# A change to a kernel

A Trainium2 kernel in Tile for eight cores. Each change is traced through the code before it is run; then its result is given, and at the end why.

## The inputs

From the reference program:

~~~python
D_MODEL = 1024
BATCH = 1
SEQ = 2048
DEPTH = 1
PLE_DIM = 256
GM_HEADS = 8
GM_HEAD_DIM = 64
GM_WIDTH = GM_HEADS * GM_HEAD_DIM
GM_CHUNK = 128
ML_HEADS = 4
ML_HEAD_DIM = 128
ML_WIDTH = ML_HEADS * ML_HEAD_DIM
ML_CHUNK = 128
QK_CONV = 4
FFN_CONV = 3
D_FF = 2816
D_MIX = GM_WIDTH + ML_WIDTH
IN_COLS = 2 * GM_WIDTH + 4 * ML_WIDTH + 2 * ML_HEADS
EPS = 1e-6
kernel_name = "hymba_style_gmlp_mlstm_hybrid"
_first_inputs = setup_float32
_narrow_inputs = setup_float32
~~~

The reference program's inputs, by name, type and shape, before any split over the cores:

~~~text
x: bfloat16 [1, 2048, 1024]
p: bfloat16 [1, 1, 2048, 256]
g_mix: bfloat16 [1, 1024]
w_in: bfloat16 [1, 1024, 3080]
gm_ln_g: bfloat16 [1, 512]
gm_ln_b: bfloat16 [1, 512]
gm_ws: bfloat16 [1, 8, 128, 128]
gm_bs: bfloat16 [1, 8, 128]
ml_conv_w: bfloat16 [1, 4, 1024]
ml_conv_b: bfloat16 [1, 1024]
ml_b_i: bfloat16 [1, 4]
ml_b_f: bfloat16 [1, 4]
ml_norm_g: bfloat16 [1, 512]
w_out: bfloat16 [1, 1024, 1024]
g_ffn: bfloat16 [1, 1024]
w_up: bfloat16 [1, 1024, 5632]
ffn_conv_w: bfloat16 [1, 3, 5632]
ffn_conv_b: bfloat16 [1, 5632]
w_down: bfloat16 [1, 2816, 1024]
g_ple: bfloat16 [1, 1024]
w_ple_gate: bfloat16 [1, 1024, 1024]
w_ple: bfloat16 [1, 256, 1024]
g_final: bfloat16 [1024]
~~~

## The kernel

This version passes the check below. Parts that the changes do not touch are left out, as marked.

~~~python
import math
import numpy as np
import concourse.bass as bass
from concourse import mybir
from concourse.libnrt import PhysicalAddress, get_dma_mask_from_physical, logical_to_physical_core_id
DT = mybir.dt
BF, F32, I32 = DT.bfloat16, DT.float32, DT.int32
AF = mybir.ActivationFunctionType
ALU = mybir.AluOpType
AX = mybir.AxisListType
EPS = 1e-6
T = 256
# ... lines 13 to 24 left out
def kernel(tc, ins, outs):
    nc = tc.nc
    table = nc.inline_tensor(_core_table(), name="core_table")
    with (
        tc.sbuf_pool(name="wring", bufs=1) as wp,
        tc.sbuf_pool(name="consts", bufs=1) as cp,
        tc.sbuf_pool(name="acts", bufs=1) as ap,
        tc.sbuf_pool(name="work", bufs=2) as kp,
        tc.psum_pool(name="ps", bufs=1) as pp,
    ):
        env = dict(tc=tc, nc=nc, ins=ins, outs=outs, table=table, wp=wp, cp=cp, ap=ap, kp=kp, pp=pp)
        _body(**env)
def _body(tc, nc, ins, outs, table, wp, cp, ap, kp, pp):
    V, S, G, PE = nc.vector, nc.scalar, nc.gpsimd, nc.tensor
    def mm_ps(shape, name):
# ... lines 40 to 45 stand in the diff
        y = kp.tile([128, n], I32, name=nm + "_y", tag="rs_y", bufs=2)
        xh = kp.tile([128, n], F32, name=nm + "_xh", tag="rs_xh", bufs=2)
        a = kp.tile([128, n], F32, name=nm + "_a", tag="rs_a", bufs=2)
        V.tensor_scalar(out=y[:], in0=x.bitcast(I32), scalar1=1, scalar2=None, op0=ALU.logical_shift_right)
        V.tensor_scalar(out=xh[:], in0=x, scalar1=-0.5, scalar2=None, op0=ALU.mult)
        V.tensor_scalar(out=y[:], in0=y[:], scalar1=-1.0, scalar2=float(0x5F3759DF), op0=ALU.mult, op1=ALU.add)
        yf = y[:].bitcast(F32)
        for it in range(2):
            if n == 1:
                V.scalar_tensor_tensor(out=a[:], in0=yf, scalar=xh[:], in1=yf, op0=ALU.mult, op1=ALU.mult)
            else:
                V.tensor_tensor(out=a[:], in0=yf, in1=yf, op=ALU.mult)
                V.tensor_tensor(out=a[:], in0=a[:], in1=xh[:], op=ALU.mult)
            V.scalar_tensor_tensor(out=out if it == 1 else yf, in0=a[:], scalar=1.5, in1=yf, op0=ALU.add, op1=ALU.mult)
    D = nc.sync.dma_start
    def bc_load(name, src, eng, tag=None):
        t = cp.tile([128, src.shape[-1]], BF, name=name, tag=tag or name)
        eng.dma_start(out=t[:], in_=src.partition_broadcast(128))
# ... lines 64 to 79 stand in the diff
    xf = ins["x"].rearrange("b s d -> (b s) d")
    for c in range(2):
        D(out=x[:, c, :], in_=xf[bass.ds(pid * T + 128 * c, 128), :])
    hrow = (pid * T + 2045) % 2048
    D(out=xh[0:3, :], in_=xf[bass.ds(hrow, 3), :])
    ctab = cp.tile([128, 32], F32, name="ctab")
    D(out=ctab[:], in_=table[bass.ds(pid, 1), :].rearrange("a b -> (a b)").partition_broadcast(128))
    def w_tile(name):
        return wp.tile([128, 4096], BF, name=name, tag="W", bufs=NW)
    def load_in(name, c0):
        t = w_tile(name)
        v = t[:].rearrange("p (k c) -> p k c", k=8)
# ... lines 92 to 97 stand in the diff
    wo = load_in("wo", 2560)
    wgv = load_in("wgv", 512)
    ws = cp.tile([128, 8, 128], BF, name="ws", tag="ws")
    D(out=ws[:], in_=ins["gm_ws"].rearrange("o h t s -> t (o h) s"))
    wu = load_in("wu", 0)
    lnb = bc_load("lnb", ins["gm_ln_b"][0], nc.sync)
    bsb = cp.tile([128, 4, 128], BF, name="bsb")
    bsv = ins["gm_bs"].rearrange("o (j i) t -> (o i) j t", i=2)
    for i in range(2):
        D(out=bsb[64 * i : 64 * i + 64, :, :], in_=bsv[i].partition_broadcast(64))
    idf = cp.tile([128, 128], F32, name="idf")
    G.memset(idf[:], 1.0)
    G.affine_select(out=idf[:], in_=idf[:], pattern=[[-1, 128]], compare_op=ALU.is_equal, fill=0.0, base=0, channel_multiplier=1)
    idb = cp.tile([128, 128], BF, name="idb")
    G.tensor_copy(idb[:], idf[:])
    cst = cp.tile([128, 2], F32, name="cst")
    LNS = math.log(128 ** -0.5)
    G.memset(cst[:, 0:1], LNS)
    ones4 = cp.tile([4, 256], F32, name="ones4")
    G.memset(ones4[:], 1.0)
    far = cp.tile([128, 128], BF, name="far")
    G.memset(far[:], 0.0)
    G.affine_select(out=far[:], in_=far[:], pattern=[[1, 128]], compare_op=ALU.is_ge, fill=1.0e30, base=0, channel_multiplier=-1)
    va = ap.tile([128, 2, 4, 129], BF, name="va")
    G.memset(va[:], 1.0)
    sel = cp.tile([68, 4, 128], BF, name="sel")
    split = cp.tile([68, 2, 256], BF, name="split")
    G.memset(sel[:], 0.0)
    for b in range(3):
        G.affine_select(out=sel[:], in_=sel[:], pattern=[[-1, 4], [0, 128]], compare_op=ALU.not_equal, fill=1.0, base=-32 * b, channel_multiplier=1)
    G.memset(split[:], 0.0)
    CW = 4 * 129
    ab_s = ap.tile([4, 2], F32, name="ab_s")
    ab_r = ap.tile([4, 8, 2], F32, name="ab_r")
    mine = ap.tile([128, CW], BF, name="mine")
    every = ap.tile([128, 8, CW], BF, name="every", tag="every")
    halo_s = ap.tile([128, 16], BF, name="halo_s")
    halo_r = ap.tile([128, 8, 16], BF, name="halo_r")
# ... lines 136 to 143 stand in the diff
        def sumsq(xin, ss, rows, n, nm):
            jk = kp.tile([128, 512], BF, name="%s_jk%d" % (nm, n), tag="jk", bufs=2)
            S.activation(jk[0:rows, :], xin[:, 512 * n : 512 * n + 512], AF.Square, accum_out=ss[0:rows, n : n + 1])
        def ss_tile(nm):
            return kp.tile([128, 2], F32, name=nm + "_ss", tag="ss", bufs=3)
        def inv_rms(ss, nm):
            v = kp.tile([128, 2], F32, name=nm + "_v", tag="nv", bufs=2)
            V.tensor_scalar(out=v[:, 0:1], in0=ss[:, 0:1], scalar1=1.0 / 1024, scalar2=EPS, op0=ALU.mult, op1=ALU.add)
            V.scalar_tensor_tensor(out=v[:, 1:2], in0=ss[:, 1:2], scalar=1.0 / 1024, in1=v[:, 0:1], op0=ALU.mult, op1=ALU.add)
            rs = kp.tile([128, 1], F32, name=nm + "_rs", tag="rs", bufs=3)
            rsqrt(rs[:], v[:, 1:2], 1, nm)
            return rs
        def norm_T(xin, rs, rows, gain, dst, nm):
            h = kp.tile([128, 1024], BF, name=nm + "_h", tag="h", bufs=2)
            for n in range(2):
                sl = slice(512 * n, 512 * n + 512)
                V.scalar_tensor_tensor(out=h[0:rows, sl], in0=xin[:, sl], scalar=rs[0:rows, :], in1=gain[0:rows, sl], op0=ALU.mult, op1=ALU.mult)
            for n in range(2):
                ps = tp_ps([128, 4, 128], BF, "%s_tp%d" % (nm, n))
# ... lines 163 to 174 stand in the diff
        for c in range(2):
            ss = ss_tile("n0%d" % c)
            for n in range(2):
                sumsq(x[:, c, :], ss, 128, n, "n0%d" % c)
            sss.append(ss)
        ssh = ss_tile("n0h")
# ... lines 181 to 199 stand in the diff
        gi, za, zm, lf, bt, at, mc = gt("gi"), gt("za"), gt("zm"), gt("lf"), gt("bt"), gt("at"), gt("mc")
        V.tensor_scalar(out=zm[:], in0=psg[0:4, 256:512], scalar1=bif32[:, 1:2], scalar2=0.0, op0=ALU.add, op1=ALU.min)
        V.tensor_scalar(out=za[:], in0=psg[0:4, 256:512], scalar1=bif32[:, 1:2], scalar2=0.0, op0=ALU.add, op1=ALU.max)
        V.tensor_tensor(out=za[:], in0=zm[:], in1=za[:], op=ALU.subtract)
        S.activation(za[:], za[:], AF.Exp)
        S.activation(za[:], za[:], AF.Ln, bias=1.0)
        V.tensor_scalar(out=gi[:], in0=psg[0:4, 0:256], scalar1=bif32[:, 0:1], scalar2=None, op0=ALU.add)
        V.tensor_tensor(out=lf[:], in0=zm[:], in1=za[:], op=ALU.subtract)
        V.tensor_tensor_scan(out=bt[:], data0=ones4[:], data1=lf[:], initial=0.0, op0=ALU.mult, op1=ALU.add)
        V.tensor_tensor(out=at[:], in0=gi[:], in1=bt[:], op=ALU.subtract)
        V.tensor_tensor_scan(out=mc[:], data0=at[:], data1=at[:], initial=-3.0e38, op0=ALU.max, op1=ALU.max)
        aw = gt("aw")
        V.tensor_scalar(out=aw[:], in0=at[:], scalar1=mc[:, 255:256], scalar2=None, op0=ALU.subtract)
        V.tensor_copy(ab_s[:, 0:1], mc[:, 255:256])
        V.tensor_copy(ab_s[:, 1:2], bt[:, 255:256])
        n_ab = send(ab_r[:], ab_s[:], s_ab)
        diag = ap.tile([128, 32, 128], BF, name="diag", tag="diag")
        for i in range(4):
            for j in range(4):
                n = 8 * j + 4 + i
                V.tensor_scalar(out=diag[:, n, :], in0=idb[:], scalar1=pcol[:, n : n + 1], scalar2=None, op0=ALU.mult)
        for i in range(4):
            for j in range(4):
# ... lines 223 to 228 stand in the diff
                PE.matmul(ps[:, 0:259], lhsT=w[:, k, 128 * i : 128 * i + 128], rhs=hT[:, k, :], start=(k == 0), stop=(k == 7))
            raw = kp.tile([128, 259], BF, name=nm + "_r", tag="raw", bufs=4)
            S.copy(raw[:], ps[:, 0:259])
            return raw
        def conv_mm(raw, blk, nm):
            ps = mm_ps([128, 512], nm + "_c")
            for j in range(4):
                PE.matmul(ps[:, 0:256], lhsT=diag[:, 8 * j + blk, :], rhs=raw[:, j : j + 256], start=(j == 0), stop=(j == 3))
            return ps
        def conv_act(ps, blk):
            S.activation(qkT[:, blk, :], ps[:, 0:256], AF.Silu, bias=pcol[:, 32 + blk : 33 + blk])
        def rows_mm(w, c, nm):
            ps = mm_ps([128, 512], "%s%d" % (nm, c))
            for k in range(8):
                PE.matmul(ps[:], lhsT=hT[:, k, 3 + 128 * c : 131 + 128 * c], rhs=w[:, k, :], start=(k == 0), stop=(k == 7))
            return ps
        def v_tile(c):
            ps = rows_mm(wv, c, "v")
            V.tensor_copy(va[:, c, :, 0:128], ps[:].rearrange("p (h e) -> p h e", h=4))
# ... lines 248 to 254 left out
        for i, src in enumerate((aw, at)):
# ... lines 256 to 269 left out
        for hp in range(2):
# ... lines 271 to 275 left out
        n_state = send(every[:], mine[:], s_state)
        V.tensor_scalar(out=tok[:].rearrange("p c h -> p (c h)"), in0=pst[:, 8:16], scalar1=LNS, scalar2=None, op0=ALU.add)
        cc.wait_inc(s_ab, n_ab, acquire=[ab_r[:]])
        sb = kp.tile([4, 8], F32, name="sb", bufs=1)
        V.tensor_tensor(out=sb[:], in0=ab_r[:, :, 1], in1=ctab[0:4, 0:8], op=ALU.mult)
        for j in range(6, -1, -1):
            V.tensor_tensor(out=sb[:, j : j + 1], in0=sb[:, j : j + 1], in1=sb[:, j + 1 : j + 2], op=ALU.add)
        L = kp.tile([4, 8], F32, name="L", bufs=1)
        V.tensor_tensor(out=L[:], in0=ab_r[:, :, 0], in1=sb[:], op=ALU.add)
        pneg = kp.tile([4, 8], F32, name="pneg", bufs=1)
        V.tensor_scalar(out=pneg[:], in0=ctab[0:4, 0:8], scalar1=-1.0, scalar2=1.0e30, op0=ALU.add, op1=ALU.mult)
        V.tensor_tensor(out=L[:], in0=L[:], in1=ctab[0:4, 0:8], op=ALU.mult)
        V.tensor_tensor(out=L[:], in0=L[:], in1=pneg[:], op=ALU.add)
        M0 = kp.tile([4, 1], F32, name="M0", bufs=1)
        V.tensor_reduce(out=M0[:], in_=L[:], op=ALU.max, axis=AX.X)
        V.tensor_tensor(out=M0[:], in0=M0[:], in1=sb[:, 0:1], op=ALU.max)
        V.tensor_scalar(out=L[:], in0=L[:], scalar1=M0[:], scalar2=None, op0=ALU.subtract)
        mt, iw, nf, rem = gt("mt"), gt("iw"), gt("nf"), gt("rem")
        mid = kp.tile([4, 256], BF, name="mid", bufs=1)
        V.tensor_scalar(out=mt[:], in0=mc[:], scalar1=M0[:], scalar2=None, op0=ALU.max)
        V.tensor_tensor(out=nf[:], in0=bt[:], in1=mt[:], op=ALU.add)
        V.tensor_copy(split[0:4, 0, :], mt[:])
        V.tensor_tensor(out=rem[:], in0=mt[:], in1=split[0:4, 0, :], op=ALU.subtract)
# ... lines 299 to 316 stand in the diff
        Wd = kp.tile([4, 4, 8], F32, name="Wd", bufs=1)
        V.tensor_tensor(out=Wd[:], in0=Wr[:].unsqueeze(1).to_broadcast([4, 4, 8]), in1=idf[0:4, 0:4].unsqueeze(2).to_broadcast([4, 4, 8]), op=ALU.mult)
        V.tensor_copy(split[0:4, 1, :], iw[:])
        V.tensor_tensor(out=split[32:36, 1, :], in0=iw[:], in1=split[0:4, 1, :], op=ALU.subtract)
        fl = kp.tile([128, 2, 4], F32, name="fl", bufs=1)
# ... lines 322 to 327 stand in the diff
            PE.matmul(pm[:, 0:128], lhsT=idb[:], rhs=far[:], start=False, stop=True)
            PE.matmul(pm[:, 256:384], lhsT=sel[:, i, :], rhs=split[:, 0, 128:256], start=True, stop=False)
            PE.matmul(pm[:, 256:384], lhsT=idb[:], rhs=far[:], start=False, stop=True)
            S.activation(E[:, i, 0:256], pm[:, 0:256], AF.Exp, scale=-1.0, bias=tok[:, 0, i : i + 1])
            S.activation(E[:, i, 256:384], pm[:, 256:384], AF.Exp, scale=-1.0, bias=tok[:, 1, i : i + 1])
        def scores(i):
            ps = mm_ps([128, 512], "sT%d" % i)
            PE.matmul(ps[:, 0:256], lhsT=kT[:, i, 0:128], rhs=qT[:, i, :], start=True, stop=True)
            PE.matmul(ps[:, 256:384], lhsT=kT[:, i, 128:256], rhs=qT[:, i, 128:256], start=True, stop=True)
            V.tensor_tensor(out=P[:, i, :], in0=ps[:, 0:384], in1=E[:, i, :], op=ALU.mult)
        def scaled_q(i):
# ... lines 339 to 384 stand in the diff
            t0 = w_tile("wout%d" % i)
            for h in range(2):
                G.tensor_copy(t0[0:1, 2048 * h : 2048 * h + 1], every[0:1, 0, 0:1])
            t = t0[:].rearrange("p (k c) -> p k c", k=4)
            D(out=t[:, 0:2, :], in_=w_out[:, 4 * i : 4 * i + 2, :])
            D(out=t[:, 2:4, :], in_=w_out[:, 4 * i + 2 : 4 * i + 4, :])
            wout.append(t)
        g_ffn = bc_load("g_ffn", ins["g_ffn"][0], nc.sync)
        frow = cp.tile([128, 2, 128], BF, name="frow")
        fcw = ins["ffn_conv_w"].rearrange("o j (i p) -> (o j i) p", p=128)
        D(out=frow[0:88, 0, :], in_=fcw[0:88, :])
        D(out=frow[0:44, 1, :], in_=fcw[88:132, :])
        D(out=frow[44:88, 1, :], in_=ins["ffn_conv_b"].rearrange("o (i p) -> (o i) p", p=128))
        pt = ap.tile([128, 2, 256], BF, name="pt")
        D(out=pt[:], in_=ins["p"].rearrange("o b (c p) d -> p (o b c) d", p=128))
        wple = cp.tile([128, 2, 1024], BF, name="wple")
# ... lines 401 to 430 stand in the diff
            for k in range(8):
# ... lines 432 to 486 stand in the diff
        for j in range(4):
            for i in range(2):
                PE.matmul(ps[64 * i : 64 * i + 64, j, :], lhsT=lnb[:, 128 * j + 64 * i : 128 * j + 64 * i + 64], rhs=wsT[:, 2 * j + i, :], start=True, stop=True)
        V.tensor_tensor(out=Bc[:], in0=ps[:], in1=bsb[:], op=ALU.add)
        for j in range(4):
            ps = mm_ps([128, 2, 128], "mx%d" % j)
            for c in range(2):
                for i in range(2):
                    PE.matmul(ps[64 * i : 64 * i + 64, c, :], lhsT=vh[:, c, 128 * j + 64 * i : 128 * j + 64 * i + 64], rhs=wsT[:, 2 * j + i, :], start=True, stop=True)
            m = kp.tile([128, 2, 128], F32, name="m%d" % j, tag="t1", bufs=8)
            V.scalar_tensor_tensor(out=m[:], in0=ps[:], scalar=pcol[:, 44 + j : 45 + j], in1=Bc[:, j, :].unsqueeze(1).to_broadcast([128, 2, 128]), op0=ALU.mult, op1=ALU.add)
            G.tensor_tensor(out=mixT[:, j, :], in0=m[:].rearrange("p c t -> p (c t)"), in1=uT[:, j, :], op=ALU.mult)
        ple = ap.tile([128, 2, 1024], BF, name="ple")
        pT = ap.tile([128, 2, 2, 128], BF, name="pT")
        ps = tp_ps([128, 4, 128], BF, "p_tp")
        for c in range(2):
            for k in range(2):
                PE.transpose(ps[:, 2 * c + k, :], pt[:, c, 128 * k : 128 * k + 128], idb[:])
        S.copy(pT[:].rearrange("p c k t -> p (c k) t"), ps[:])
        fcol = cp.tile([128, 4, 44], F32, name="fcol")
        for i in range(2):
            ps = tp_ps([128, 128], BF, "frow_tp%d" % i)
            PE.transpose(ps[:, 0:88], frow[0:88, i, :], idb[0:88, 0:88])
            S.copy(fcol[:, 2 * i : 2 * i + 2, :].rearrange("p a b -> p (a b)"), ps[:, 0:88])
        def ple_tile(c, n):
            ps = mm_ps([128, 512], "ple%d%d" % (c, n))
            for k in range(2):
                PE.matmul(ps[:], lhsT=pT[:, c, k, :], rhs=wple[:, k, 512 * n : 512 * n + 512], start=(k == 0), stop=(k == 1))
            S.activation(ple[:, c, 512 * n : 512 * n + 512], ps[:], AF.Copy, scale=0.5)
        ple_tile(0, 0)
        ple_tile(0, 1)
        n1ss = {}
        def out_proj(c):
            n1ss[c] = ss_tile("n1%d" % c)
            for n in range(2):
                ps = mm_ps([128, 512], "wo%d%d" % (c, n))
                for k in range(8):
# ... lines 524 to 550 stand in the diff
        hs = kp.tile([128, 16], F32, name="hs", bufs=1)
        V.tensor_reduce(out=hs[:], in_=ht[:], op=ALU.add, axis=AX.X)
        V.tensor_copy(h2T[:, :, 0:2], hs[:].rearrange("p (k t) -> p k t", k=8))
        aTs = [ap.tile([128, n, 256], BF, name="aT%d" % j, tag=tg) for j, (n, tg) in enumerate(((6, "E"), (6, "P"), (8, "qkT"), (2, "uT")))]
        aT = [t[:, j, :] for t in aTs for j in range(t.shape[1])]
        for i in range(22):
            cv = []
            for s in range(2):
# ... lines 559 to 562 left out
                else:
                    ps = mm_ps([128, 512], "up%d_%d" % (i, s))
                    up(i, s, ps, 0, 258)
                t = kp.tile([128, 256], F32, name="fc%d_%d" % (i, s), tag="t1", bufs=8)
                S.activation(t[:], ps[:, 2:258], AF.Identity, bias=fcol[:, 3, ci : ci + 1], scale=fcol[:, 2, ci : ci + 1])
                for j in (1, 0):
                    V.scalar_tensor_tensor(out=t[:], in0=ps[:, j : j + 256], scalar=fcol[:, j, ci : ci + 1], in1=t[:], op0=ALU.mult, op1=ALU.add)
                cv.append(t)
            sa = kp.tile([128, 256], F32, name="sa%d" % i, tag="t1", bufs=8)
            S.activation(sa[:], cv[0][:], AF.Silu)
            G.tensor_tensor(out=aT[i], in0=sa[:], in1=cv[1][:], op=ALU.mult)
# ... lines 574 to 606 stand in the diff
            return ss
        def final(c, ss):
# ... lines 609 to 615 stand in the diff
        with in_order():
            down(0, 0, s20)
            down(0, 1, s20)
            rs = inv_rms(s20, "n20")
            down(1, 0, s21)
# ... lines 621 to 628 stand in the diff
~~~

## The check

Each version is built for the chip and then run in the instruction-level simulator with its race detector on. The run must end, and the outputs must be finite and agree with the reference within bounds. A version can fail by a data race, a semaphore race, a deadlock, NaN or inf, wrong values, a read of memory that it has not written, or a refusal by the build. The simulator fills memory that was never written with NaN and refuses most reads of bytes that still belong to an earlier tile. Tile gives a tile its slot at its first write; tiles of one tag take their slots in the order in which the code first writes them, while other ready work may be reordered; a deadlock over slots is found when the kernel is built.

## Change 1, to the kernel above

~~~diff
--- before.py
+++ after.py
@@ -40,6 +40,10 @@
         return pp.tile(shape, F32, name=name, tag="mm", bufs=6)
     def in_order():
         return tc.manual_schedule(engines={mybir.EngineType.PE})
+    def warm(n, nm):
+        ps = pp.tile([128, 512], F32, name=nm, tag="tp", bufs=2)
+        for _ in range(n):
+            PE.matmul(ps[:], lhsT=hot[:, 0:128], rhs=hot[:], start=True, stop=True)
     def tp_ps(shape, dtype, name):
         return pp.tile(shape, dtype, name=name, tag="tp", bufs=2)
     def rsqrt(out, x, n, nm):
@@ -64,16 +68,10 @@
         return t
     w_in = ins["w_in"].rearrange("o (k p) c -> p (o k) c", p=128)
     prow = cp.tile([128, 128], BF, name="prow")
-    g_mix = bc_load("g_mix", ins["g_mix"][0], S)
-    S.dma_start(out=prow[0:32, :], in_=ins["ml_conv_w"].rearrange("o j (i p) -> (o j i) p", p=128))
-    S.dma_start(out=prow[32:40, :], in_=ins["ml_conv_b"].rearrange("o (i p) -> (o i) p", p=128))
-    S.dma_start(out=prow[40:44, :], in_=ins["ml_norm_g"].rearrange("o (i p) -> (o i) p", p=128))
-    S.dma_start(out=prow[44:48, :], in_=ins["gm_ln_g"].rearrange("o (i p) -> (o i) p", p=128))
-    wgate = cp.tile([128, 8, 8], BF, name="wgate")
-    S.dma_start(out=wgate[:], in_=w_in[:, :, 3072:3080])
-    bif = cp.tile([4, 2], BF, name="bif")
-    S.dma_start(out=bif[:, 0:1], in_=ins["ml_b_i"].rearrange("o h -> h o"))
-    S.dma_start(out=bif[:, 1:2], in_=ins["ml_b_f"].rearrange("o h -> h o"))
+    hot = cp.tile([128, 512], BF, name="hot")
+    V.memset(hot[:], 0.0)
+    jk0 = kp.tile([128, 512], BF, name="jk0", tag="jk", bufs=2)
+    S.activation(jk0[:, 0:1], hot[:, 0:1], AF.Square)
     x = ap.tile([128, 2, 1024], BF, name="x")
     xh = ap.tile([128, 1024], BF, name="xh", tag="uT")
     pid = nc.sync.partition_id()
@@ -92,6 +90,16 @@
         D(out=v[:, 0:4, :], in_=w_in[:, 0:4, c0 : c0 + 512])
         D(out=v[:, 4:8, :], in_=w_in[:, 4:8, c0 : c0 + 512])
         return v
+    D(out=prow[0:32, :], in_=ins["ml_conv_w"].rearrange("o j (i p) -> (o j i) p", p=128))
+    D(out=prow[32:40, :], in_=ins["ml_conv_b"].rearrange("o (i p) -> (o i) p", p=128))
+    D(out=prow[40:44, :], in_=ins["ml_norm_g"].rearrange("o (i p) -> (o i) p", p=128))
+    D(out=prow[44:48, :], in_=ins["gm_ln_g"].rearrange("o (i p) -> (o i) p", p=128))
+    D(out=prow[48:56, :], in_=ins["g_mix"].rearrange("o (i p) -> (o i) p", p=128))
+    wgate = cp.tile([128, 8, 8], BF, name="wgate")
+    D(out=wgate[:], in_=w_in[:, :, 3072:3080])
+    bif = cp.tile([4, 2], BF, name="bif")
+    D(out=bif[:, 0:1], in_=ins["ml_b_i"].rearrange("o h -> h o"))
+    D(out=bif[:, 1:2], in_=ins["ml_b_f"].rearrange("o h -> h o"))
     wk = load_in("wk", 1536)
     wv = load_in("wv", 2048)
     wq = load_in("wq", 1024)
@@ -136,8 +144,8 @@
     yr = [ap.tile([128, 8, 1024], BF, name="yr%d" % c) for c in range(2)]
     grp = [list(range(8))]
     shared = [ab_r[:], every[:], halo_r[:], yr[0][:], yr[1][:]]
-    with tc.collective(replica_groups=grp, shared_outs=shared, sems=5) as cc:
-        s_ab, s_state, s_halo, s_y0, s_y1 = cc.sems
+    with tc.collective(replica_groups=grp, shared_outs=shared, sems=7) as cc:
+        s_ab, s_state, s_halo, *s_y = cc.sems
         def send(dst, src, sem):
             return cc.remote_dma_broadcast_einops(dst, src, remote_sem=sem, repeat="R p f -> S p R f")
         hT = ap.tile([128, 8, 259], BF, name="hT", tag="hT")
@@ -163,12 +171,19 @@
                 for k in range(4):
                     o = 512 * n + 128 * k
                     PE.transpose(ps[:, k, 0:rows], h[0:rows, o : o + 128], idb[0:rows, 0:rows])
-                if rows < 128:
-                    V.tensor_scalar(out=dst[:, 4 * n : 4 * n + 4, :], in0=ps[:, :, 0:rows], scalar1=ctab[:, 16:17], scalar2=None, op0=ALU.mult)
-                elif n == 0:
+                if n == 0:
                     V.tensor_copy(dst[:, 0:4, :], ps[:])
                 else:
                     S.copy(dst[:, 4:8, :], ps[:])
+        def norm0_T(xin, rs, rows, gcol, dst, nm):
+            h = kp.tile([128, 1024], BF, name=nm + "_h", tag="h", bufs=2)
+            V.tensor_scalar(out=h[0:rows, :], in0=xin, scalar1=rs[0:rows, :], scalar2=None, op0=ALU.mult)
+            for n in range(2):
+                ps = tp_ps([128, 4, 128], BF, "%s_tp%d" % (nm, n))
+                for k in range(4):
+                    o = 512 * n + 128 * k
+                    PE.transpose(ps[:, k, 0:rows], h[0:rows, o : o + 128], idb[0:rows, 0:rows])
+                V.tensor_tensor(out=dst[:, 4 * n : 4 * n + 4, :], in0=ps[:, :, 0:rows], in1=gcol[:, 4 * n : 4 * n + 4].unsqueeze(2).to_broadcast([128, 4, rows]), op=ALU.mult)
         order = tc.manual_schedule(engines={mybir.EngineType.PE, mybir.EngineType.Activation})
         order.__enter__()
         sss = []
@@ -181,19 +196,22 @@
         V.memset(ssh[:], 1.0)
         for n in range(2):
             sumsq(xh[0:3, :], ssh, 3, n, "n0h")
-        pcol = cp.tile([128, 48], F32, name="pcol")
+        pcol = cp.tile([128, 56], F32, name="pcol")
+        warm(8, "warm0")
         ps = tp_ps([128, 128], BF, "prow_tp")
-        PE.transpose(ps[:, 0:48], prow[0:48, :], idb[0:48, 0:48])
+        PE.transpose(ps[:, 0:56], prow[0:56, :], idb[0:56, 0:56])
+        V.tensor_copy(pcol[:], ps[:, 0:56])
+        ghalo = cp.tile([128, 8], F32, name="ghalo")
+        V.tensor_scalar(out=ghalo[:], in0=pcol[:, 48:56], scalar1=ctab[:, 16:17], scalar2=None, op0=ALU.mult)
         for c in range(2):
             rs = inv_rms(sss[c], "n0%d" % c)
-            norm_T(x[:, c, :], rs, 128, g_mix, hT[:, :, 3 + 128 * c : 131 + 128 * c], "n0%d" % c)
-        V.tensor_copy(pcol[:], ps[:, 0:48])
+            norm0_T(x[:, c, :], rs, 128, pcol[:, 48:56], hT[:, :, 3 + 128 * c : 131 + 128 * c], "n0%d" % c)
         psg = mm_ps([128, 512], "psg")
         for j in (1, 0):
             for k in range(8):
                 PE.matmul(psg[0:4, 256 * j : 256 * j + 256], lhsT=wgate[:, k, 4 * j : 4 * j + 4], rhs=hT[:, k, 3:259], start=(k == 0), stop=(k == 7))
         rs = inv_rms(ssh, "n0h")
-        norm_T(xh[0:3, :], rs, 3, g_mix, hT[:, :, 0:3], "n0h")
+        norm0_T(xh[0:3, :], rs, 3, ghalo, hT[:, :, 0:3], "n0h")
         bif32 = cp.tile([4, 2], F32, name="bif32")
         V.tensor_copy(bif32[:], bif[:])
         gt = lambda n: kp.tile([4, 256], F32, name=n, tag="t1", bufs=8)
@@ -223,6 +241,7 @@
                 n = 8 * j + i
                 G.tensor_scalar(out=diag[:, n, :], in0=idb[:], scalar1=pcol[:, n : n + 1], scalar2=None, op0=ALU.mult)
         G.memset(yr[0][:].rearrange("p a b -> p (a b)").bitcast(F32), 0.0)
+        G.memset(yr[1][:].rearrange("p a b -> p (a b)").bitcast(F32), 0.0)
         def proj(w, i, nm):
             ps = mm_ps([128, 512], nm)
             for k in range(8):
@@ -299,18 +318,19 @@
         V.tensor_copy(mid[:], rem[:])
         V.tensor_copy(split[32:36, 0, :], rem[:])
         V.tensor_tensor(out=split[64:68, 0, :], in0=rem[:], in1=mid[:], op=ALU.subtract)
-        oth = ap.tile([128, 2, 512], BF, name="oth")
-        def o_tile(c):
-            ps = rows_mm(wo, c, "o")
-            S.activation(oth[:, c, :], ps[:], AF.Tanh, scale=0.5)
+        G.affine_select(out=ws[:], in_=ws[:], pattern=[[0, 8], [-1, 128]], compare_op=ALU.is_ge, fill=0.0, base=0, channel_multiplier=1)
         conv_act(conv_mm(raws[0], 0, "q0"), 0)
         raws.append(proj(wq, 2, "q2"))
         conv_act(conv_mm(raws[1], 1, "q1"), 1)
         raws.append(proj(wq, 3, "q3"))
         conv_act(conv_mm(raws[2], 2, "q2"), 2)
-        o_tile(0)
+        wsT = cp.tile([128, 8, 128], BF, name="wsT")
+        for n in range(2):
+            ps = tp_ps([128, 4, 128], BF, "ws_tp%d" % n)
+            for i in range(4):
+                PE.transpose(ps[:, i, :], ws[:, 4 * n + i, :], idb[:])
+            V.tensor_copy(wsT[:, 4 * n : 4 * n + 4, :], ps[:])
         conv_act(conv_mm(raws[3], 3, "q3"), 3)
-        o_tile(1)
         Wr = kp.tile([4, 8], F32, name="Wr", bufs=1)
         S.activation(Wr[:], L[:], AF.Exp)
         S.activation(iw[:], mt[:], AF.Exp, scale=-1.0, bias=M0[:])
@@ -322,6 +342,7 @@
         E = ap.tile([128, 4, 384], BF, name="E")
         P = ap.tile([128, 4, 384], BF, name="P")
         qs = ap.tile([128, 4, 256], BF, name="qs")
+        oth = ap.tile([128, 2, 512], BF, name="oth")
         def decay(i):
             pm = mm_ps([128, 512], "mt%d" % i)
             PE.matmul(pm[:, 0:256], lhsT=sel[:, i, :], rhs=split[:, 0, :], start=True, stop=False)
@@ -339,46 +360,39 @@
             pq = mm_ps([128, 512], "iw%d" % i)
             PE.matmul(pq[:, 0:256], lhsT=sel[:, i, :], rhs=split[:, 1, :], start=True, stop=True)
             V.tensor_tensor(out=qs[:, i, :], in0=pq[:, 0:256], in1=qT[:, i, :], op=ALU.mult)
-        for i in range(4):
-            decay(i)
-        gv_ps = [rows_mm(wgv, 0, "gv")]
+        decay(0)
+        decay(1)
+        ps_o = rows_mm(wo, 0, "o")
         psx = tp_ps([128, 512], F32, "w_b")
         PE.matmul(psx[:, 0:32], lhsT=ones4[:, 0:128], rhs=Wd[:].rearrange("p h j -> p (h j)"), start=True, stop=True)
         for c in range(2):
             PE.transpose(psx[:, 32 + 4 * c : 36 + 4 * c], nf[:, 128 * c : 128 * c + 128], idf[0:4, 0:4])
         Wb = kp.tile([128, 4, 8], F32, name="Wb", bufs=1)
         V.tensor_copy(Wb[:].rearrange("p h j -> p (h j)"), psx[:, 0:32])
+        decay(2)
+        decay(3)
         S.activation(fl[:].rearrange("p c h -> p (c h)"), psx[:, 32:40], AF.Exp, scale=-1.0)
-        for i in range(4):
-            scores(i)
-            scaled_q(i)
+        S.activation(oth[:, 0, :], ps_o[:], AF.Tanh, scale=0.5)
         cc.wait_inc(s_state, n_state, acquire=[every[:]])
         scl = ap.tile([128, 4, 7, 129], BF, name="scl", tag="diag")
         for i in range(4):
             for j in range(7):
-                eng = G if j == 6 else V
+                eng = G if j >= 5 else V
                 eng.tensor_scalar(out=scl[:, i, j, :], in0=every[:, j, 129 * i : 129 * i + 129], scalar1=Wb[:, i, j : j + 1], scalar2=None, op0=ALU.mult)
-        G.affine_select(out=ws[:], in_=ws[:], pattern=[[0, 8], [-1, 128]], compare_op=ALU.is_ge, fill=0.0, base=0, channel_multiplier=1)
+        ps_o = rows_mm(wo, 1, "o")
+        S.activation(oth[:, 1, :], ps_o[:], AF.Tanh, scale=0.5)
+        gv_ps = [rows_mm(wgv, 0, "gv")]
+        for i in range(4):
+            scores(i)
+            scaled_q(i)
         gv_ps.append(rows_mm(wgv, 1, "gv"))
-        G.memset(yr[1][:].rearrange("p a b -> p (a b)").bitcast(F32), 0.0)
-        wsT = cp.tile([128, 8, 128], BF, name="wsT")
-        for n in range(2):
-            ps = tp_ps([128, 4, 128], BF, "ws_tp%d" % n)
-            for i in range(4):
-                PE.transpose(ps[:, i, :], ws[:, 4 * n + i, :], idb[:])
-            V.tensor_copy(wsT[:, 4 * n : 4 * n + 4, :], ps[:])
-        vh = ap.tile([128, 2, 512], BF, name="vh")
-        for c in range(2):
-            g = kp.tile([128, 512], F32, name="g%d" % c, tag="t2", bufs=4)
-            S.activation(g[:], gv_ps[c][:], AF.Gelu)
-            st = kp.tile([128, 6], F32, name="bst%d" % c, tag="bst", bufs=2)
-            V.bn_stats(st[:], g[:])
-            mv = kp.tile([128, 2], F32, name="bmv%d" % c, tag="bmv", bufs=2)
-            V.bn_aggr(mv[:], st[:])
-            V.tensor_scalar(out=mv[:, 1:2], in0=mv[:, 1:2], scalar1=EPS, scalar2=None, op0=ALU.add)
-            rs = kp.tile([128, 1], F32, name="lnr%d" % c, tag="rs", bufs=3)
-            rsqrt(rs[:], mv[:, 1:2], 1, "ln%d" % c)
-            V.tensor_scalar(out=vh[:, c, :], in0=g[:], scalar1=mv[:, 0:1], scalar2=rs[:], op0=ALU.subtract, op1=ALU.mult)
+        C0 = ap.tile([128, 4, 129], BF, name="C0")
+        for hp in range(2):
+            ps = mm_ps([128, 2, 129], "c0%d" % hp)
+            for i in range(2):
+                for j in range(7):
+                    PE.matmul(ps[:, i, :], lhsT=idb[:], rhs=scl[:, 2 * hp + i, j, :], start=(j == 0), stop=(j == 6))
+            V.tensor_copy(C0[:, 2 * hp : 2 * hp + 2, :], ps[:])
         w_out = ins["w_out"].rearrange("o (k p) c -> p (o k) c", p=128)
         wout = []
         for i in range(2):
@@ -401,30 +415,24 @@
         D(out=wple[:], in_=ins["w_ple"].rearrange("o (k p) c -> p (o k) c", p=128))
         w_up = ins["w_up"].rearrange("o (k p) c -> p (o k) c", p=128)
         wup = []
-        for i in range(11):
+        def load_up(i, after=None):
             t = w_tile("wup%d" % i)[:].rearrange("p (k s c) -> p k s c", k=8, s=2)
             for s in range(2):
+                if after is not None:
+                    V.tensor_copy(t[0:1, 0, s, 0:1], after)
                 c0 = 2816 * s + 256 * i
                 D(out=t[:, :, s, :], in_=w_up[:, :, c0 : c0 + 256])
             wup.append(t)
-            if i == 5:
-                g_ple = bc_load("g_ple", ins["g_ple"][0], nc.sync, "g_mix")
-                g_fin = bc_load("g_fin", ins["g_final"][:], nc.sync, "ws")
-        w_dn = ins["w_down"].rearrange("o (k p) c -> p (o k) c", p=128)
-        wdn = []
-        for i in range(6):
-            n = min(4, 22 - 4 * i)
-            t = w_tile("wdn%d" % i)[:].rearrange("p (k c) -> p k c", k=4)
-            for h in range(n // 2):
-                D(out=t[:, 2 * h : 2 * h + 2, :], in_=w_dn[:, 4 * i + 2 * h : 4 * i + 2 * h + 2, :])
-            wdn.append(t)
-        w_pg = ins["w_ple_gate"].rearrange("o (k p) c -> p (o k) c", p=128)
-        wpg = []
-        for i in range(2):
-            t = w_tile("wpg%d" % i)[:].rearrange("p (k c) -> p k c", k=4)
-            D(out=t[:, 0:2, :], in_=w_pg[:, 4 * i : 4 * i + 2, :])
-            D(out=t[:, 2:4, :], in_=w_pg[:, 4 * i + 2 : 4 * i + 4, :])
-            wpg.append(t)
+        for i in range(5):
+            load_up(i)
+        g_ple = bc_load("g_ple", ins["g_ple"][0], nc.sync)
+        g_fin = bc_load("g_fin", ins["g_final"][:], nc.sync, "ws")
+        vh = ap.tile([128, 2, 512], BF, name="vh")
+        gs = []
+        for c in range(2):
+            g = kp.tile([128, 512], F32, name="g%d" % c, tag="t2", bufs=4)
+            S.activation(g[:], gv_ps[c][:], AF.Gelu)
+            gs.append(g)
         uT = ap.tile([128, 4, 256], BF, name="uT", tag="uT")
         def u_tile(j):
             ps = mm_ps([128, 512], "u%d" % j)
@@ -432,55 +440,54 @@
                 PE.matmul(ps[:, 0:256], lhsT=wu[:, k, 128 * j : 128 * j + 128], rhs=hT[:, k, 3:259], start=(k == 0), stop=(k == 7))
             S.activation(uT[:, j, :], ps[:, 0:256], AF.Gelu)
         u_tile(0)
-        u_tile(1)
-        C0 = ap.tile([128, 4, 129], BF, name="C0")
-        for hp in range(2):
-            ps = mm_ps([128, 2, 129], "c0%d" % hp)
-            for i in range(2):
-                for j in range(7):
-                    PE.matmul(ps[:, i, :], lhsT=idb[:], rhs=scl[:, 2 * hp + i, j, :], start=(j == 0), stop=(j == 6))
-            V.tensor_copy(C0[:, 2 * hp : 2 * hp + 2, :], ps[:])
         x1 = ap.tile([128, 2, 1024], F32, name="x1", tag="diag")
         h2T = ap.tile([128, 8, 258], BF, name="h2T", tag="hT")
         mixT = ap.tile([128, 8, 256], BF, name="mixT")
-        def head_out(c):
-            z = kp.tile([128, 4, 128], F32, name="z%d" % c, tag="t2", bufs=4)
-            dn = kp.tile([128, 4], F32, name="dn%d" % c, tag="dn", bufs=2)
-            dm = kp.tile([128, 4], F32, name="dm%d" % c, tag="dm", bufs=2)
-            zs = kp.tile([128, 4], F32, name="zs%d" % c, tag="zs", bufs=2)
-            zj = kp.tile([128, 128], BF, name="zj%d" % c, tag="zj", bufs=2)
+        z = kp.tile([128, 2, 4, 128], F32, name="z", tag="z", bufs=1)
+        zj = kp.tile([128, 128], BF, name="zj", tag="zj", bufs=2)
+        dn = kp.tile([128, 2, 4], F32, name="dn", bufs=1)
+        dm = kp.tile([128, 2, 4], F32, name="dm", bufs=1)
+        zs = kp.tile([128, 8], F32, name="zs", bufs=1)
+        zr = kp.tile([128, 8], F32, name="zr", bufs=1)
+        for c in (1, 0):
             for hp in range(2):
                 ps = mm_ps([128, 2, 129], "nm%d%d" % (c, hp))
-                with in_order():
-                    for i in range(2):
-                        hh = 2 * hp + i
-                        if c == 0:
-                            PE.matmul(ps[:, i, :], lhsT=P[:, hh, 0:128], rhs=va[:, 0, hh, :], start=True, stop=False)
-                        else:
-                            PE.matmul(ps[:, i, :], lhsT=P[:, hh, 128:256], rhs=va[:, 0, hh, :], start=True, stop=False)
-                            PE.matmul(ps[:, i, :], lhsT=P[:, hh, 256:384], rhs=va[:, 1, hh, :], start=False, stop=False)
-                        PE.matmul(ps[:, i, :], lhsT=qs[:, hh, 128 * c : 128 * c + 128], rhs=C0[:, hh, :], start=False, stop=True)
-                V.scalar_tensor_tensor(out=z[:, 2 * hp : 2 * hp + 2, :], in0=oth[:, c, 256 * hp : 256 * hp + 256].rearrange("p (h e) -> p h e", h=2), scalar=1.0, in1=ps[:, :, 0:128], op0=ALU.add, op1=ALU.mult)
                 for i in range(2):
-                    S.activation(zj[:], z[:, 2 * hp + i, :], AF.Square, accum_out=zs[:, 2 * hp + i : 2 * hp + i + 1])
-                V.tensor_copy(dn[:, 2 * hp : 2 * hp + 2], ps[:, :, 128])
-            V.scalar_tensor_tensor(out=dm[:], in0=dn[:], scalar=-1.0, in1=dn[:], op0=ALU.mult, op1=ALU.max)
-            V.tensor_tensor(out=dm[:], in0=dm[:], in1=fl[:, c, :], op=ALU.max)
-            V.scalar_tensor_tensor(out=dm[:], in0=dm[:], scalar=4.0 * EPS, in1=dm[:], op0=ALU.mult, op1=ALU.mult)
-            V.scalar_tensor_tensor(out=zs[:], in0=zs[:], scalar=1.0 / 128, in1=dm[:], op0=ALU.mult, op1=ALU.add)
-            zr = kp.tile([128, 4], F32, name="zr%d" % c, tag="zr", bufs=2)
-            rsqrt(zr[:], zs[:], 4, "zr%d" % c)
-            hn = kp.tile([128, 4, 128], BF, name="hn%d" % c, tag="hn", bufs=2)
-            V.tensor_tensor(out=hn[:], in0=z[:], in1=zr[:].unsqueeze(2).to_broadcast([128, 4, 128]), op=ALU.mult)
-            return hn
-        def head_T(c, hn):
+                    hh = 2 * hp + i
+                    if c == 0:
+                        PE.matmul(ps[:, i, :], lhsT=P[:, hh, 0:128], rhs=va[:, 0, hh, :], start=True, stop=False)
+                    else:
+                        PE.matmul(ps[:, i, :], lhsT=P[:, hh, 128:256], rhs=va[:, 0, hh, :], start=True, stop=False)
+                        PE.matmul(ps[:, i, :], lhsT=P[:, hh, 256:384], rhs=va[:, 1, hh, :], start=False, stop=False)
+                    PE.matmul(ps[:, i, :], lhsT=qs[:, hh, 128 * c : 128 * c + 128], rhs=C0[:, hh, :], start=False, stop=True)
+                V.scalar_tensor_tensor(out=z[:, c, 2 * hp : 2 * hp + 2, :], in0=oth[:, c, 256 * hp : 256 * hp + 256].rearrange("p (h e) -> p h e", h=2), scalar=1.0, in1=ps[:, :, 0:128], op0=ALU.add, op1=ALU.mult)
+                V.tensor_copy(dn[:, c, 2 * hp : 2 * hp + 2], ps[:, :, 128])
+                for i in range(2):
+                    S.activation(zj[:], z[:, c, 2 * hp + i, :], AF.Square, accum_out=zs[:, 4 * c + 2 * hp + i : 4 * c + 2 * hp + i + 1])
+        V.scalar_tensor_tensor(out=dm[:], in0=dn[:], scalar=-1.0, in1=dn[:], op0=ALU.mult, op1=ALU.max)
+        V.tensor_tensor(out=dm[:], in0=dm[:], in1=fl[:], op=ALU.max)
+        V.scalar_tensor_tensor(out=dm[:], in0=dm[:], scalar=4.0 * EPS, in1=dm[:], op0=ALU.mult, op1=ALU.mult)
+        V.scalar_tensor_tensor(out=zs[:], in0=zs[:], scalar=1.0 / 128, in1=dm[:].rearrange("p c h -> p (c h)"), op0=ALU.mult, op1=ALU.add)
+        rsqrt(zr[:], zs[:], 8, "zr")
+        hn = kp.tile([128, 2, 4, 128], BF, name="hn", tag="hn", bufs=1)
+        for c in (1, 0):
+            V.tensor_tensor(out=hn[:, c], in0=z[:, c], in1=zr[:, 4 * c : 4 * c + 4].unsqueeze(2).to_broadcast([128, 4, 128]), op=ALU.mult)
+        def head_T(c):
             ps = tp_ps([128, 4, 128], BF, "hn_tp%d" % c)
             for i in range(4):
-                PE.transpose(ps[:, i, :], hn[:, i, :], idb[:])
+                PE.transpose(ps[:, i, :], hn[:, c, i, :], idb[:])
             V.tensor_tensor(out=mixT[:, 4:8, 128 * c : 128 * c + 128], in0=ps[:], in1=pcol[:, 40:44].unsqueeze(2).to_broadcast([128, 4, 128]), op=ALU.mult)
-        hn1 = head_out(1)
+        for c in range(2):
+            st = kp.tile([128, 6], F32, name="bst%d" % c, tag="bst", bufs=2)
+            V.bn_stats(st[:], gs[c][:])
+            mv = kp.tile([128, 2], F32, name="bmv%d" % c, tag="bmv", bufs=2)
+            V.bn_aggr(mv[:], st[:])
+            V.tensor_scalar(out=mv[:, 1:2], in0=mv[:, 1:2], scalar1=EPS, scalar2=None, op0=ALU.add)
+            rs = kp.tile([128, 1], F32, name="lnr%d" % c, tag="rs", bufs=3)
+            rsqrt(rs[:], mv[:, 1:2], 1, "ln%d" % c)
+            V.tensor_scalar(out=vh[:, c, :], in0=gs[c][:], scalar1=mv[:, 0:1], scalar2=rs[:], op0=ALU.subtract, op1=ALU.mult)
+        u_tile(1)
         u_tile(2)
-        hn0 = head_out(0)
         u_tile(3)
         Bc = cp.tile([128, 4, 128], F32, name="Bc")
         ps = mm_ps([128, 4, 128], "Bc_ps")
@@ -524,27 +531,44 @@
                     PE.matmul(ps[:], lhsT=mixT[:, k, 128 * c : 128 * c + 128], rhs=wout[k // 4][:, k % 4, 512 * n : 512 * n + 512], start=(k == 0), stop=(k == 7))
                 V.tensor_tensor(out=x1[:, c, 512 * n : 512 * n + 512], in0=ps[:], in1=x[:, c, 512 * n : 512 * n + 512], op=ALU.add)
                 sumsq(x1[:, c, :], n1ss[c], 128, n, "n1%d" % c)
-        head_T(1, hn1)
+        head_T(1)
         out_proj(1)
         rs = inv_rms(n1ss[1], "n11")
-        head_T(0, hn0)
+        head_T(0)
         out_proj(0)
         norm_T(x1[:, 1, :], rs, 128, g_ffn, h2T[:, :, 130:258], "n11")
         V.tensor_copy(halo_s[:].rearrange("p (k t) -> p k t", k=8), h2T[:, :, 256:258])
         n_halo = send(halo_r[:], halo_s[:], s_halo)
         cc.wait_inc(s_halo, n_halo, acquire=[halo_r[:]])
+        for i in range(5, 11):
+            load_up(i, halo_s[0:1, 0:1] if i < 7 else None)
+        w_dn = ins["w_down"].rearrange("o (k p) c -> p (o k) c", p=128)
+        wdn = []
+        for i in range(6):
+            n = min(4, 22 - 4 * i)
+            t = w_tile("wdn%d" % i)[:].rearrange("p (k c) -> p k c", k=4)
+            for h in range(n // 2):
+                D(out=t[:, 2 * h : 2 * h + 2, :], in_=w_dn[:, 4 * i + 2 * h : 4 * i + 2 * h + 2, :])
+            wdn.append(t)
+        w_pg = ins["w_ple_gate"].rearrange("o (k p) c -> p (o k) c", p=128)
+        wpg = []
+        for i in range(2):
+            t = w_tile("wpg%d" % i)[:].rearrange("p (k c) -> p k c", k=4)
+            D(out=t[:, 0:2, :], in_=w_pg[:, 4 * i : 4 * i + 2, :])
+            D(out=t[:, 2:4, :], in_=w_pg[:, 4 * i + 2 : 4 * i + 4, :])
+            wpg.append(t)
         def up(i, s, ps, lo, hi):
             for k in range(8):
                 PE.matmul(ps[:, lo:hi], lhsT=wup[i // 2][:, k, s, 128 * (i % 2) : 128 * (i % 2) + 128], rhs=h2T[:, k, lo:hi], start=(k == 0), stop=(k == 7))
         early = {}
         rs = inv_rms(n1ss[0], "n10")
-        for i in range(2):
+        ple_tile(1, 0)
+        ple_tile(1, 1)
+        for i in range(3):
             for s in range(2):
                 early[i, s] = mm_ps([128, 512], "up%d_%d" % (i, s))
                 up(i, s, early[i, s], 130, 258)
         norm_T(x1[:, 0, :], rs, 128, g_ffn, h2T[:, :, 2:130], "n10")
-        ple_tile(1, 0)
-        ple_tile(1, 1)
         order.__exit__(None, None, None)
         ht = kp.tile([128, 16, 8], F32, name="ht", bufs=1)
         V.tensor_tensor(out=ht[:], in0=halo_r[:].rearrange("p j f -> p f j"), in1=ctab[:, 8:16].unsqueeze(1).to_broadcast([128, 16, 8]), op=ALU.mult)
@@ -574,33 +598,40 @@
         ys = ap.tile([128, 2, 1024], BF, name="ys", tag="every")
         h3T = ap.tile([128, 2, 8, 128], BF, name="h3T", tag="mixT")
         ov = outs[0].rearrange("b (r c p) d -> p c (b r) d", c=2, p=128)
-        def to_rank0(dst, src, sem):
+        def to_rank0(dst, src, sems):
             for arm in tc.SwitchCoreId([mybir.EngineType.Pool]):
                 base = arm.logical - arm.logical % 8
                 phys = [logical_to_physical_core_id(base + q, arm.node_id_4) for q in range(8)]
                 rank = arm.logical % 8
                 if rank == 0:
-                    n = sum(get_dma_mask_from_physical(phys[q], phys[0]).bit_count() for q in range(1, 8))
-                    cc.wait_inc(sem, n, acquire=[dst[:]])
+                    for sem, lo, hi in ((sems[0], 1, 4), (sems[1], 4, 8)):
+                        n = sum(get_dma_mask_from_physical(phys[q], phys[0]).bit_count() for q in range(lo, hi))
+                        cc.wait_inc(sem, n, acquire=[dst[:, lo:hi, :]])
                 else:
                     to = PhysicalAddress.from_phys(phys[0])
                     mask = get_dma_mask_from_physical(phys[rank], phys[0])
-                    cc.remote_dma(dst[:, rank, :], src, remote_sem=sem, pid=to.pnc, routing_id=to.rid, dma_engine_mask=mask)
+                    cc.remote_dma(dst[:, rank, :], src, remote_sem=sems[rank // 4], pid=to.pnc, routing_id=to.rid, dma_engine_mask=mask)
         def down(c, n, ss):
             ps = mm_ps([128, 512], "dn%d%d" % (c, n))
             for k in range(22):
                 PE.matmul(ps[:], lhsT=aT[k][:, 128 * c : 128 * c + 128], rhs=wdn[k // 4][:, k % 4, 512 * n : 512 * n + 512], start=(k == 0), stop=(k == 21))
             V.tensor_tensor(out=x1[:, c, 512 * n : 512 * n + 512], in0=ps[:], in1=x1[:, c, 512 * n : 512 * n + 512], op=ALU.add)
             sumsq(x1[:, c, :], ss, 128, n, "n2%d" % c)
-        def gate(c):
-            ss = ss_tile("fin%d" % c)
+        def gate_mm(c):
+            out = []
             for n in range(2):
                 sl = slice(512 * n, 512 * n + 512)
                 ps = mm_ps([128, 512], "gt%d%d" % (c, n))
                 for k in range(8):
                     PE.matmul(ps[:], lhsT=h3T[:, c, k, :], rhs=wpg[k // 4][:, k % 4, sl], start=(k == 0), stop=(k == 7))
+                out.append(ps)
+            return out
+        def gate(c, pss):
+            ss = ss_tile("fin%d" % c)
+            for n in range(2):
+                sl = slice(512 * n, 512 * n + 512)
                 th = kp.tile([128, 512], F32, name="th%d%d" % (c, n), tag="t2", bufs=4)
-                S.activation(th[:], ps[:], AF.Tanh, scale=0.5)
+                S.activation(th[:], pss[n][:], AF.Tanh, scale=0.5)
                 V.scalar_tensor_tensor(out=th[:], in0=th[:], scalar=1.0, in1=ple[:, c, sl], op0=ALU.add, op1=ALU.mult)
                 V.tensor_tensor(out=x1[:, c, sl], in0=x1[:, c, sl], in1=th[:], op=ALU.add)
                 sumsq(x1[:, c, :], ss, 128, n, "fin%d" % c)
@@ -609,7 +640,7 @@
             rs = inv_rms(ss, "fin%d" % c)
             V.scalar_tensor_tensor(out=ys[:, c, :], in0=x1[:, c, :], scalar=rs[:], in1=g_fin[:], op0=ALU.mult, op1=ALU.mult)
             D(out=ov[:, c, 0:1, :], in_=ys[:, c : c + 1, :])
-            to_rank0(yr[c], ys[:, c, :], (s_y0, s_y1)[c])
+            to_rank0(yr[c], ys[:, c, :], s_y[2 * c : 2 * c + 2])
             D(out=ov[:, c, 1:4, :], in_=yr[c][:, 1:4, :])
             D(out=ov[:, c, 4:8, :], in_=yr[c][:, 4:8, :])
         s20, s21 = ss_tile("n20"), ss_tile("n21")
@@ -621,8 +652,11 @@
             norm_T(x1[:, 0, :], rs, 128, g_ple, h3T[:, 0], "n20")
             down(1, 1, s21)
             rs = inv_rms(s21, "n21")
-            ss0 = gate(0)
+            g0 = gate_mm(0)
+            warm(14, "warm1")
             norm_T(x1[:, 1, :], rs, 128, g_ple, h3T[:, 1], "n21")
-            ss1 = gate(1)
+            ss0 = gate(0, g0)
+            g1 = gate_mm(1)
+            ss1 = gate(1, g1)
         final(0, ss0)
         final(1, ss1)
~~~

### Trace

1. The hunks in order.
 - New `warm`: writes tag "tp" PSUM, reads `hot`.
 - The ACT-queue loads of `g_mix`, `prow`, `wgate`, `bif` go; `hot` and `jk0` (tag "jk") arrive.
 - The same small loads on `D`, with `g_mix` as `prow[48:56]`.
 - `sems=7`, with `*s_y` taking four.
 - `norm0_T` added; `norm_T` loses its 3-row branch.
 - `pcol` has 56 columns; `ghalo` and `warm(8)` added.
 - `yr[1]` memset moved up.
 - `ws` select, `wsT` and `oth` work moved; scores after `scl`; `C0` earlier; `scl` on G for `j >= 5`.
 - W-tag loads split: `wup` 0-4, later 5-10, then `wdn`, `wpg`; `g_ple` gets its own tag.
 - Heads batched: `z`, `dn`, `dm`, `zs`, `zr`, `hn`.
 - `early` holds 6 tiles, not 4.
 - `to_rank0` takes two semaphores; `gate` split; `warm(14)`.

2. Front loads. `PE.transpose(ps[:, 0:56], prow[0:56, :], idb[0:56, 0:56])` needs rows 0-55. The five DMAs write 0:32, 32:40, 40:44, 44:48, 48:56, so no row is unwritten. Row 48+i holds gains 128i to 128i+127, so `pcol[:, 48 + i]` is indexed by partition p, which after the transpose is feature 128i+p. That matches `gcol[:, 4 * n : 4 * n + 4]` against block 4n+k.

3. `norm0_T`. `h` is x times rs; the gain multiplies after the transpose. The operand `ps` is the only PSUM input, and `gcol` is SBUF F32 with a zero-step last dim: legal for the Vector engine. For the halo, rows=3, `h[0:3]` is fully written, and columns 0:3 of each block are read. An odd 2-byte transpose spills one half-word into column 3 of the same block, which is not read. `ghalo` carries the `ctab[:, 16:17]` mask the old branch applied, and is written from `pcol` before use. Values agree up to bf16 rounding.

4. `hot` and `warm`. `V.memset(hot[:], 0.0)` covers [128, 512]; the matmul reads 128 columns stationary and 512 moving, writing 2 KiB, one bank. Each of the 8 or 14 matmuls restarts the same tile on one engine; PSUM writes land in issue order per the Trainium skill's PSUM page. Nothing reads the tile, so its slot frees after the last matmul. Slots: `warm0` A, `prow_tp` B, `n00_tp0` A, `n00_tp1` B after `V.tensor_copy(pcol[:], ps[:, 0:56])`. That copy depends only on the transpose, so no cycle. `jk0` column 0 is written and never read.

5. `ws` and `wsT`. The in-place G select follows the `ws` DMA and precedes the transposes by data dependence. Can PE, held in order, stall there? G's select needs only the DMA, with no later PE work behind it. `g_fin` with tag "ws" first writes after those transposes, traced later. Closed.

6. PSUM tag "mm", 6 slots. `decay(0)`, `decay(1)` use two, `o0` one, `mt2`, `mt3` two. ACT's order is E0, E1, E2, E3, fl, oth0, so `o0` waits for E2, E3 and `fl`, whose source `psx` is on "tp". After `o1`, `gv0` stays held through the four scores pairs; `sTi` and `iwi` are released by V operations whose inputs `E` and `qT` already exist. `gv1` makes two held, leaving four for `c00`, `c01`. The Gelus then free both before `u0` and the `nm` tiles. No cycle.

7. `C0` before the Gelus: PE waits for `scl`, V and G wait for `every`, which depends on each core's earlier `send(every[:], mine[:], s_state)`. No core needs its own `C0` before that send. `scl` in "diag" waits for the last `conv_mm`, traced above; `x1` in the same tag waits for the C0 matmuls, traced above it. G's extra `j == 5` reads SBUF and writes SBUF only.

8. Heads. `zs` column is 4c+2hp+i: c=1 hp=0 i=0 gives 4, c=1 hp=1 i=1 gives 7, c=0 hp=1 i=1 gives 3; all eight are written before `zs` is read whole. `dm[:].rearrange("p c h -> p (c h)")` has the same order, and `zr[:, 4 * c : 4 * c + 4]` selects the right half. `fl` is [128, 2, 4], matching `dm`. `rsqrt` takes n=8 through the tensor branch. In `nm`, group i=1's start clears the bank's bits, but group i=0 has ended; the dropped inner `in_order()` is covered by `order`, still open on PE. `zj` is one tile overwritten by ACT in turn and never read.

9. W ring. The count NW is left out. First-write order is wk, wv, wq, wo, wgv, wu, wout0-1, wup0-4, wup5-10, wdn0-5, wpg0-1. PE's visible last uses follow that order: wo, wgv, wu, wout, wup. Does `V.tensor_copy(t[0:1, 0, s, 0:1], after)` tie a knot? It needs `halo_s` and a free slot; `halo_s` needs `out_proj(1)` and wout, earlier in the ring. Each DMA afterwards overwrites the one seeded element, and s=0 and s=1 areas are disjoint. `early` for i=0,1,2 reads `wup[0]`, `wup[1]`, both among the five loaded before the gate. Closed.

10. Does `early` with six tiles starve "mm"? `ple_tile(1, 0)` and `ple_tile(1, 1)` now come before; their ACT copies precede n10's copy in ACT order and need only PE. After six tiles are held, the next PE work is n10's transposes on "tp". In the FFN loop the first new tile is up3_0, which waits for up0's readers. The condition choosing `early` is in left-out lines; `early[2, s]` either is used, or is dead with no later reader, and either way no slot stays stuck. Columns 130:258 are finished before a group on 0:130 starts, and `first_mm` clears bits, not data.

11. Final exchange. Ranks 1-3 have `rank // 4` = 0 and ranks 4-7 have 1; rank 0's waits sum ranges (1, 4) and (4, 8), so each wait equals everything sent to that semaphore. `s_y[2 * c : 2 * c + 2]` gives 0-1 and 2-3 of the four; no increment can satisfy another's wait. Acquires `1:4` and `4:8` match the two output reads exactly; row 0 of `yr` is not read. The `yr[1]` memset now sits beside that of `yr[0]`, ahead of the state and halo sends, so it moves only further from the remote writes.

12. Gate tail. `gate_mm(0)` holds two "mm" slots, `warm1` sits on "tp" between n20 and n21; `gate(0, g0)` frees both before `gate_mm(1)` asks for more. `norm_T` n20 reads `x1[:, 0]` before `gate` updates it. "ss" first writes s20, s21, fin0, fin1 over 3 slots; fin1 takes s20's, already read by `inv_rms(s20, "n20")`.

13. Space: `z` 4096 bytes and `hot` 1024 are the main additions; `g_ple` replaces `g_mix` at 2048, and `hn` keeps 2 KiB. With NW and other tiles left out, the total cannot be formed; this remains the main uncertainty.

14. No fault was reached. The riskiest new access is the split arrival into `yr`, closed by `cc.remote_dma(dst[:, rank, :], src, remote_sem=sems[rank // 4], ...)` agreeing with the (1, 4) and (4, 8) waits. The next risk is six held PSUM banks, closed by `ple_tile` moving ahead of them. The forecast is that the version passes, with a refusal for space as the remaining doubt.

Verdict before the run: it passes the check (chance of passing: 82 in 100).

### Result

The version passed the check.

## Why change 1 passed

A near version read memory that it had not written, or went out of bounds:

~~~text
concourse.bass_interp.WorkerFailure: Worker process crashed during simulation: 2 (exit code 1), 3 (exit code 1), 4 (exit code 1), 5 (exit code 1), 6 (exit code 1), 7 (exit code 1), 8 (exit code 1)
Worker 2 raised RuntimeError: Attempt to read data for sbuf tensor yr1_194 (id: 38) accessed memory that's uninitialized
(The other workers' errors are in this exception's `raised`, and on stderr.)
~~~

From that version to this one:

~~~diff
--- before.py
+++ after.py
@@ -242,4 +242,5 @@
                 G.tensor_scalar(out=diag[:, n, :], in0=idb[:], scalar1=pcol[:, n : n + 1], scalar2=None, op0=ALU.mult)
         G.memset(yr[0][:].rearrange("p a b -> p (a b)").bitcast(F32), 0.0)
+        G.memset(yr[1][:].rearrange("p a b -> p (a b)").bitcast(F32), 0.0)
         def proj(w, i, nm):
             ps = mm_ps([128, 512], nm)
~~~

The place where this could most easily have broken is the last output copy. `to_rank0` sends each row to rank 0 only, but `D(out=ov[:, c, 1:4, :], in_=yr[c][:, 1:4, :])` and the `4:8` copy after it stand outside `tc.SwitchCoreId`, so every core runs them. On ranks 1 to 7 the arm only sends; no peer writes their own `yr[c]`. The bytes those copies read there come from the memsets alone.

The change takes `G.memset(yr[1]...)` away from its old place after `gv_ps.append(rows_mm(wgv, 1, "gv"))` and puts it beside the one for `yr[0]`. The near version differs by that one added line and stops with "sbuf tensor yr1_194 ... uninitialized". Seven workers, 2 to 8, crashed; worker 1 is not listed. It is likely rank 0, whose rows 1 to 7 the peers would fill. The message names the tensor but not the instruction; the two `D` copies of `yr[1]` are the likely readers, being the only reads of it printed. `yr[0]` kept its memset and is not named.

The deciding rule, that bytes must be written on every core that reads them, comes from the message; the code supplies the unconditional copies.

On a chip. No chip run of this version is shown, and a pass in the simulator leaves that open.

The trace in hindsight. Step 11 came nearest: it matched sends, waits and reads for rank 0, and noted that the memset "now sits beside that of `yr[0]`". It did not ask what ranks 1 to 7 read, so the memset's purpose, initialising their copies, went unseen.

Step 5 is false in "traced later": no later step traces `g_fin`. The printed code closes it: its load is written after both `wsT` loops. Step 7's "traced above" for the last `conv_mm` is false in the same way: no earlier step traces it. The printed code closes that too, since `conv_act(conv_mm(raws[3], 3, "q3"), 3)` is written before the first write of `scl`.

Step 10 rested on left-out lines for how `early` is used and for the order of columns 0:130; step 9 did not have NW. The pass settles the doubt over space in step 13, and any slot deadlock in steps 9 and 10, for this build. The other counts recompute as stated.

To carry over. When a change moves or drops a memset of a buffer filled by remote writes, list the cores that receive those writes and the cores that run the reads: a copy outside the per-core arms needs bytes written on every core.
